# A change to a kernel

A Trainium2 kernel in Tile. Each change is traced through the code before it is run; then its result is given, and at the end why.

## The inputs

From the reference program:

~~~python
D_MODEL = 2048
BATCH = 1
SEQ = 256
DEPTH = 1
DEC_BATCH = 8
DEC_SEQ = 16
PAST_LEN = 128
CHUNK = 64
D_POOL = D_MODEL
POOL_WINDOWS = (2, 4, 8, 16)
N_POOL_GROUPS = len(POOL_WINDOWS)
POOL_GROUP = D_POOL // N_POOL_GROUPS
POOL_KEEP = max(POOL_WINDOWS) - 1
D_INNER = 2 * D_MODEL
SSD_HEAD_DIM = 64
SSD_HEADS = D_INNER // SSD_HEAD_DIM
SSD_GROUPS = 8
HEADS_PER_GROUP = SSD_HEADS // SSD_GROUPS
D_STATE = 128
CONV_W = 4
D_CONV = D_INNER + 2 * SSD_GROUPS * D_STATE
SSD_CHUNK = CHUNK
NORM_GROUP = D_INNER // SSD_GROUPS
D_FF = 4 * D_MODEL
N_BRANCH = 2
OFF_POOL = 0
OFF_Z = OFF_POOL + D_POOL
OFF_XBC = OFF_Z + D_INNER
OFF_DT = OFF_XBC + D_CONV
OFF_GATE = OFF_DT + SSD_HEADS
IN_COLS = OFF_GATE + N_BRANCH * D_MODEL
EPS = 1e-6
kernel_name = 'hybrid_pool_ssd_stream_step'
_drawn_inputs = setup_inputs
def setup_inputs(seed: int = 0) -> dict:
    key = jax.random.key(seed)
    ks = jax.random.split(key, 24)
    f32 = jnp.float32
    nrm = lambda k, shape, s: jax.random.normal(k, shape, f32) * s
    dt0 = jnp.exp(jax.random.uniform(ks[9], (DEPTH, SSD_HEADS), f32, math.log(1e-3), math.log(1e-1)))
    return {
        'x_prompt': nrm(ks[0], (BATCH, SEQ, D_MODEL), 1.0),
        'x_sample': nrm(ks[1], (DEC_BATCH, DEC_SEQ, D_MODEL), 1.0),
        'state_pool': nrm(ks[2], (DEPTH, DEC_BATCH, POOL_KEEP, D_POOL), 1.0),
        'state_conv': nrm(ks[3], (DEPTH, DEC_BATCH, CONV_W - 1, D_CONV), 1.0),
        'state_ssm': nrm(ks[4], (DEPTH, DEC_BATCH, SSD_HEADS, SSD_HEAD_DIM, D_STATE), 0.1),
        'w_in': nrm(ks[5], (DEPTH, D_MODEL, IN_COLS), D_MODEL ** -0.5),
        'pool_w': nrm(ks[6], (DEPTH, N_POOL_GROUPS, POOL_GROUP, POOL_GROUP), POOL_GROUP ** -0.5),
        'pool_scale': 1.0 + nrm(ks[7], (DEPTH, D_POOL), 0.1),
        'conv_w': nrm(ks[8], (DEPTH, CONV_W, D_CONV), CONV_W ** -0.5),
        'conv_b': nrm(ks[10], (DEPTH, D_CONV), 0.01),
        'dt_bias': dt0 + jnp.log(-jnp.expm1(-dt0)),
        'a_log': jnp.log(jax.random.uniform(ks[11], (DEPTH, SSD_HEADS), f32, 1.0, 16.0)),
        'd_skip': 1.0 + nrm(ks[12], (DEPTH, SSD_HEADS), 0.1),
        'ssd_norm': 1.0 + nrm(ks[13], (DEPTH, D_INNER), 0.1),
        'w_pool_proj': nrm(ks[14], (DEPTH, D_POOL, D_MODEL), D_POOL ** -0.5),
        'w_ssd_proj': nrm(ks[15], (DEPTH, D_INNER, D_MODEL), D_INNER ** -0.5),
        'w_out': nrm(ks[16], (DEPTH, D_MODEL, D_MODEL), D_MODEL ** -0.5),
        'g_mix_pre': 1.0 + nrm(ks[17], (DEPTH, D_MODEL), 0.1),
        'g_mix_post': 1.0 + nrm(ks[18], (DEPTH, D_MODEL), 0.1),
        'w_up': nrm(ks[19], (DEPTH, D_MODEL, D_FF), D_MODEL ** -0.5),
        'w_down': nrm(ks[20], (DEPTH, D_FF, D_MODEL), D_FF ** -0.5),
        'g_mlp_pre': 1.0 + nrm(ks[21], (DEPTH, D_MODEL), 0.1),
        'g_mlp_post': 1.0 + nrm(ks[22], (DEPTH, D_MODEL), 0.1),
    }
def setup_inputs(seed=0):
    import zlib
    import numpy as np
    out = dict(_drawn_inputs(seed))
    spreads = {}
    factors = {'conv_b': 3.425}
    for name, (base, spread) in spreads.items():
        noise = np.random.default_rng([zlib.crc32(name.encode()), seed]).standard_normal(out[name].shape)
        drawn = base * np.exp(spread * noise) if base else spread * noise
        out[name] = __import__('jax').numpy.asarray(drawn.astype(out[name].dtype))
    for name, factor in factors.items():
        out[name] = (out[name] * factor).astype(out[name].dtype)
    return out
~~~

## The kernel

This version passes the check below. Parts that the changes do not touch are left out, as marked.

~~~python
from contextlib import ExitStack, nullcontext
import concourse.bass as bass
import concourse.tile as tile
from concourse import mybir
F32 = mybir.dt.float32
F32R = mybir.dt.float32r
I32 = mybir.dt.int32
AF = mybir.ActivationFunctionType
ALU = mybir.AluOpType
PSUM = bass.MemoryType.PSUM
DRAM = bass.MemoryType.DRAM
P = 128
T = 384
TP = 256
NB = 8
# ... lines 16 to 19 left out
NH = 64
# ... lines 21 to 26 left out
V_GPRE, V_GMLP, V_PSC, V_CW, V_CB, V_NRM, V_DSK, V_DTB, V_ALOG, V_END = 0, 16, 32, 48, 240, 288, 320, 352, 353, 384
def build(ctx, tc, io):
    nc = tc.nc
    v, s, te, gp, sy = nc.vector, nc.scalar, nc.tensor, nc.gpsimd, nc.sync
    consts = ctx.enter_context(tc.tile_pool(name="consts", bufs=1))
    wpool = ctx.enter_context(tc.tile_pool(name="wpool", bufs=3))
    psum = {}
    def banks(**kinds):
        psum.pop("stack", ExitStack()).close()
        psum["stack"] = ExitStack()
        for kind, n in kinds.items():
            name = f"ps_{kind}{psum.setdefault('turn', 0)}"
            psum[kind] = psum["stack"].enter_context(tc.tile_pool(name=name, bufs=n, space=PSUM, reuse_waits="tile"))
        psum["turn"] += 1
    ctx.callback(lambda: psum["stack"].close())
    banks(mm=4, ss=4)
    dram = ctx.enter_context(tc.tile_pool(name="dram", bufs=1, space=DRAM))
    cst = consts.tile([P, 352], F32, name="cst")
    rt = consts.tile([P, 128], F32, name="rt")
    vec = consts.tile([P, V_END], F32, name="vec")
# ... lines 47 to 52 left out
    def bank(kind, name):
        return psum[kind].tile([P, 512], F32, tag=kind, name=name)
    hold = [None, None]
    def behind(ins):
        return nullcontext() if ins is None else tc.issue_after(ins.ins)
    def wfetch(src, name):
        w = wpool.tile([P, 1024], F32, tag="w", name=f"w_{name}")
        sy.dma_start(w, src)
        return w, name
    def wsplit(f):
        w, name = f
        h = wpool.tile([P, 1024], F32R, tag="wh", name=f"wh_{name}")
        l = wpool.tile([P, 1024], F32R, tag="wl", name=f"wl_{name}")
        with behind(hold[0]):
            s.activation(h, w, AF.Copy)
        with behind(hold[1]):
            v.tensor_tensor(l, w, h.bitcast(F32), ALU.subtract)
        return h, l
    def wload(src, name):
        return wsplit(wfetch(src, name))
    def mm3(out, wh, wl, xh, xl, first, last):
        te.matmul(out, wh, xh, start=first, stop=False)
        te.matmul(out, wh, xl, start=False, stop=False)
        return te.matmul(out, wl, xh, start=False, stop=last)
    def half(o, q, wl_, rhs):
        h, l = wl_
        for k in range(8):
            i = q * 8 + k
            c = slice(k * P, k * P + P)
# ... lines 82 to 84 left out
    def proj(units, rhs, name):
        o = mmtile(f"pj_{name}")[:, :T]
        for q, src in enumerate(units):
            half(o, q, ready.pop(f"{name}_{q}", None) or wload(src, f"{name}_{q}"), rhs)
        return o
    def newton(pool, ms, shape, name):
# ... lines 91 to 93 left out
        for c in (3.0, 12.0, 768.0):
# ... lines 95 to 99 left out
            v.scalar_tensor_tensor(out=y, in0=a, scalar=c, in1=y, op0=ALU.subtract, op1=ALU.mult)
        v.tensor_scalar(y, y, -1.0 / 8192.0, None, ALU.mult)
        return y
    def rms_bc(pool, sumsq, n, name, after=None, keep=None):
        st = sstile(f"st_{name}")
        for b in range(3):
            te.matmul(st[:, b * 2 : b * 2 + 2], sumsq[:, b * P : b * P + P], ones[:, :2], start=True, stop=True)
        ms = pool.tile([P, 3], F32, tag="ms", name=f"ms_{name}")
        v.tensor_scalar(ms, st[:, 0:6:2], 1.0 / n, EPS, ALU.mult, ALU.add)
        y = newton(pool, ms, [P, 3], name)
        if keep is not None:
# ... lines 111 to 115 left out
        with behind(after):
# ... lines 117 to 119 left out
    chunk = lambda nm: [[dram.tile([P, 512], F32, name=f"{nm}_scr{i}_{b}") for b in range(3)] for i in range(4)]
    pp_scr, ma_scr, gb_scr = chunk("pp"), chunk("ma"), chunk("gb")
# ... lines 122 to 125 left out
    dec_scr = dram.tile([NH, NB], F32, name="dec_scr")
    turn = [0]
    DEPTH = 4
    spare, rawp = [None], [None]
    def split4(w, name):
# ... lines 131 to 135 left out
        s.activation(h, w, AF.Copy)
        v.tensor_tensor(l, w, h.bitcast(F32), ALU.subtract)
        return h, l
    def run(items, far=8):
        units = [x for x in items if isinstance(x, tuple)]
        n = len(units)
        got, hl = [None] * n, [None] * n
        def fetch(i):
            if i < n and units[i][0]:
                got[i] = units[i][0]()
        def prep(i):
            if i < n:
                hl[i] = units[i][1](got[i])
        def begin():
            for i in range(far):
                fetch(i)
            for i in range(DEPTH):
                prep(i)
        def rest():
            i = -1
            for x in items:
                if not isinstance(x, tuple):
                    x()
                    continue
                i += 1
                _, _, mm, post, soon = x
                if mm is None:
                    continue
                fetch(i + far)
                mm(hl[i])
                if soon:
                    post()
                prep(i + DEPTH)
                if not soon:
                    post()
                hl[i] = got[i] = None
        return begin, rest
    nothing = lambda *_: None
    def token_sums(t8, sf, sh, sl, k, wait=False):
        a11, a12 = t8[:, k, :P], t8[:, 4 + k.start : 4 + k.stop, :P]
        a21, a22 = t8[:, k, P:TP], t8[:, 4 + k.start : 4 + k.stop, P:TP]
        f = [sf[:, i, :, :] for i in range(4)]
        v.tensor_tensor(f[0], a22, a21, ALU.subtract)
        v.tensor_tensor(f[3], a11, a12, ALU.subtract)
# ... lines 180 to 192 stand in the diff
        srcs = dict(zip(NAMES, src))
        def add(d, n):
            v.tensor_tensor(raw[d], raw[d], raw[n], ALU.add)
        steps = [
            ("11", True, [(0, at(0, 0)), (7, at(0, 2))], nothing),
            ("12", True, [(8, at(0, 2))], lambda: add("11", "12")),
            ("21", True, [(1, at(4, 0)), (7, at(4, 2))], nothing),
            ("22", True, [(2, sm(3)), (8, at(4, 2))], lambda: add("12", "22")),
            ("11", False, [(4, sm(0))], lambda: add("22", "11")),
            ("12", False, [(6, sm(2))], lambda: add("21", "22")),
            ("22", False, [(5, sm(1))], nothing),
            ("21", False, [(3, at(4, 1))], nothing),
        ]
        begins, ends = {7: 0, 8: 1}, {7: 2, 8: 3}
        out = []
        for j, (kd, load, uses, then) in enumerate(steps):
# ... lines 209 to 215 stand in the diff
                def prep(_, j=j, q=q, kd=kd, hc=hc, then=then):
                    hl = split4(raw[kd][:, hc], f"{nm}_{j}_{q}")
                    if q:
                        then()
                    return hl
                def mm(hl, j=j, q=q, uses=uses, outs=outs):
                    if j == 0 and q == 0:
                        t2.extend(bank(tbank, f"t2_{nm}_{i}") for i in range(2))
                    if q == 0:
                        outs += [t2[r - 7] if r >= 7 else mmtile(f"wd{nm}_{r}") for r, _ in uses]
                    wh, wl = hl
                    for k2 in range(2):
                        k = q * 2 + k2
                        c = slice(k2 * 512, k2 * 512 + 512)
                        for (r, a), o in zip(uses, outs):
                            ah, al = a(k)
                            first = k == 0 and (r < 7 or begins[r] == j)
                            fin = k == 3 and (r < 7 or ends[r] == j)
                            te.matmul(o, ah, wh[:, c], start=first, stop=False)
                            te.matmul(o, ah, wl[:, c], start=False, stop=False)
                            te.matmul(o, al, wh[:, c], start=False, stop=fin)
                def post(j=j, q=q, uses=uses, outs=outs):
                    if q == 0:
                        return
                    for (r, _), o in zip(uses, outs):
                        if r < 7 or ends[r] == j:
                            evict(r, o)
                    extra(j)
                out.append((fetch if load else None, prep, mm, post, False))
        return out
    def outward(pool, tag="ev", bufs=3):
        def go(dst, o, first, name):
            e = pool.tile([P, 512], F32, tag=tag, name=f"ev_{name}", bufs=bufs)
            s.copy(e, o)
            if first:
                gp.dma_start(dst, e)
            else:
                gp.dma_start(dst, e, accum_op=ALU.add)
        return go
    def plain_unit(src, name, lhs, o, opened, first, fin, then):
        def mm(hl):
            if opened is not None:
                o.extend(opened())
            wh, wl = hl
            for k2 in range(2):
                c = slice(k2 * 512, k2 * 512 + 512)
                for b in range(3):
                    ah, al = lhs(k2, b)
                    te.matmul(o[b], ah, wh[:, c], start=first and k2 == 0, stop=False)
                    te.matmul(o[b], ah, wl[:, c], start=False, stop=False)
                    te.matmul(o[b], al, wh[:, c], start=False, stop=fin and k2 == 1)
        return (lambda: wfetch(src, name), lambda w: split4(*w), mm, then, False)
    def moving(o, units, lhs, tail, done):
        nk = len(lhs)
        def mm(b, wh, wl, k, k2):
            t = slice(b * P, b * P + P)
            c = slice(k2 * 512, k2 * 512 + 512)
# ... lines 273 to 276 left out
        n = len(units)
        for kp in range(n - tail):
            wh, wl = wload(*units[kp])
            for k2 in range(2):
                for b in range(3):
                    mm(b, wh, wl, kp * 2 + k2, k2)
        w = [wload(*units[kp]) for kp in range(n - tail, n)]
        for b in range(3):
            for i, (wh, wl) in enumerate(w):
                for k2 in range(2):
                    mm(b, wh, wl, (n - tail + i) * 2 + k2, k2)
            done(b)
    win = io["w_in"]
    def in_units(i):
        return [win[i, 0], win[i, 1]]
    main = ExitStack()
    small = main.enter_context(tc.tile_pool(name="small", bufs=1, side="right"))
    xgp = main.enter_context(tc.tile_pool(name="xgp", bufs=1, side="right"))
# ... lines 295 to 297 left out
    pha = ExitStack()
    pa = pha.enter_context(tc.tile_pool(name="pha", bufs=2, reuse_waits="tile"))
    def xload(lo, hi):
        for k in range(lo, hi):
            x = pa.tile([P, T], F32, name=f"x{k}", bufs=1)
            sy.dma_start(x, io["xT"][k])
            xr.append(x)
    def xsplit(lo, hi):
        for k in range(lo, hi):
# ... lines 307 to 309 left out
            g1 = vec[:, V_GPRE + k : V_GPRE + k + 1]
            s.activation(h, x, AF.Copy, scale=g1)
            v.scalar_tensor_tensor(out=l, in0=x, scalar=g1, in1=h.bitcast(F32), op0=ALU.mult, op1=ALU.subtract)
            xg.append((h, l))
    gp.dma_start(vec, io["vec"])
    warm = pa.tile([P, 512], mybir.dt.bfloat16, name="warm", bufs=1)
    gp.memset(warm, 0.0)
    wt = mmtile("warm_o")
    for _ in range(NWARM):
        te.matmul(wt, warm[:, :P], warm, start=True, stop=True)
    w = wpool.tile([P, 1024], F32, tag="w", name="w_p0_0")
    h = wpool.tile([P, 1024], F32R, tag="wh", name="wh_p0_0")
    l = wpool.tile([P, 1024], F32R, tag="wl", name="wl_p0_0")
    for c in (slice(0, 512), slice(512, 1024)):
        sy.dma_start(w[:, c], win[1, 0][:, c])
        xload(len(xr), len(xr) + 4)
        s.activation(h[:, c], w[:, c], AF.Copy)
        v.tensor_tensor(l[:, c], w[:, c], h[:, c].bitcast(F32), ALU.subtract)
    w0 = h, l
# ... lines 329 to 337 left out
    half(ps, 0, w0, xg)
# ... lines 339 to 346 left out
    sy.dma_start(cst[:, :C_MASK], io["cst"][:, :C_MASK])
    sy.dma_start(cst2, io["cst"][:, C_MASK:])
# ... lines 349 to 357 left out
    s.copy(rstd, rms_bc(pa, acc, DM, "x", keep=rt[:, :3]))
    pha.close()
    def dt_phase(pb):
        ps = proj(in_units(0), xg, "dt")
        n64 = lambda nm: pb.tile([NH, T], F32, name=nm)
        dtb = vec[:NH, V_DTB : V_DTB + 1]
        alog = vec[:NH, V_ALOG : V_ALOG + 1]
        nA = pb.tile([NH, 1], F32, name="nA")
        s.activation(nA, alog, AF.Exp)
        raw, ab, e, t1, t2, q = (n64(x) for x in ("raw", "ab", "e", "t1", "t2", "q"))
        v.tensor_tensor(raw, ps[:NH], rstd[:NH], ALU.mult)
        s.activation(ab, raw, AF.Abs, bias=dtb)
        s.activation(e, ab, AF.Exp, scale=-1.0)
# ... lines 371 to 378 left out
        v.tensor_scalar(raw, raw, dtb, 0.0, ALU.add, ALU.max)
        dt, cum = n64("dt"), n64("cum")
        v.scalar_tensor_tensor(out=dt, in0=q, scalar=2.0, in1=raw, op0=ALU.mult, op1=ALU.add)
        dta, we, dtw = n64("dta"), n64("we"), n64("dtw")
        v.tensor_scalar(dta, dt, nA, -1.0, ALU.mult, ALU.mult)
        v.tensor_tensor_scan(cum, cst2[:NH, C_SCAN - C_MASK : C_SCAN - C_MASK + T], dta, 0.0, ALU.mult, ALU.add)
        sy.dma_start(cum_scr, cum)
        nb = n64("nb")
        tot = pb.tile([NH, 1], F32, name="tot")
        v.tensor_tensor(tot, cum[:, 127:128], cum[:, 255:256], ALU.add)
        v.tensor_scalar(nb[:, :P], cum[:, :P], cum[:, 127:128], -1.0, ALU.subtract, ALU.mult)
        v.tensor_scalar(we[:, :P], cum[:, :P], tot, -1.0, ALU.subtract, ALU.mult)
        v.tensor_scalar(we[:, P:TP], cum[:, P:TP], cum[:, 255:256], -1.0, ALU.subtract, ALU.mult)
        cs = cum[:, TP:].rearrange("h (b t) -> h b t", b=NB)
        last = cs[:, :, TS_ - 1 : TS_]
        v.tensor_tensor(
            we[:, TP:].rearrange("h (b t) -> h b t", b=NB), last.to_broadcast([NH, NB, TS_]), cs, ALU.subtract
        )
        s.activation(we, we, AF.Exp)
        v.tensor_tensor(dtw, dt, we, ALU.mult)
        s.activation(nb[:, TP:], cum[:, TP:], AF.Exp)
        dec = pb.tile([NH, NB], F32, name="dec")
        s.activation(dec, last.squeeze(2), AF.Exp)
        sy.dma_start(dec_scr, dec)
        sy.dma_start(decb, dec_scr.partition_broadcast(P))
        srcs = [cum[:, i * P : i * P + P] for i in range(3)] + [dt[:, i * P : i * P + P] for i in range(3)]
        srcs += [dtw[:, i * P : i * P + P] for i in range(3)] + [nb[:, :P], nb[:, TP:]]
        for r in range(2):
            part = srcs[r * 8 : r * 8 + 8]
            o = sstile(f"tk{r}")
            for i, a in enumerate(part):
                te.transpose(o[:, i * NH : i * NH + NH], a, ident[:NH, :NH])
            v.tensor_copy(
                tok[:, r * 8 : r * 8 + len(part), :].rearrange("p a h -> p (a h)"), o[:, : len(part) * NH]
            )
# ... lines 414 to 420 stand in the diff
    temp = {}
    tstack = ExitStack()
    pc1 = tstack.enter_context(tc.tile_pool(name="phc", bufs=1, reuse_waits="tile"))
    pc2 = tstack.enter_context(tc.tile_pool(name="phc2", bufs=2, reuse_waits="tile"))
    pbufs = []
    for i in range(2):
# ... lines 427 to 465 stand in the diff
        bf = pbufs[k % 2]
        pv = bf[:, 15:271]
        sv = bf[:, 271:].rearrange("p (b t) -> p b t", b=NB)
        made = []
        def scaled():
            v.tensor_tensor(pv, ps[:, :TP], rstd[:, :TP], ALU.mult)
            v.tensor_tensor(
                sv[:, :, 15:],
                ps[:, TP:].rearrange("p (b t) -> p b t", b=NB),
                rstd[:, TP:].rearrange("p (b t) -> p b t", b=NB),
                ALU.mult,
            )
        def windows():
            stg = pc2.tile([P, 9, 15], F32, tag="stg", name=f"pstg{k}")
            s.copy(stg[:, 0, :], bf[:, 256:271])
            s.copy(stg[:, 1:, :], sv[:, :, 16:])
            gp.dma_start(io["new_pool"][k], stg)
            cur, sh = bf, 1
            while sh < w:
                nx = pc2.tile([P, 519], F32, tag="win", name=f"win{k}_{sh}")
                lo = 2 * sh - 1
                v.tensor_tensor(nx[:, lo:], cur[:, lo:], cur[:, lo - sh : 519 - sh], ALU.add)
                cur, sh = nx, sh * 2
            d = pc2.tile([P, T], F32, tag="d", name=f"d{k}")
            made.append(d)
            v.scalar_tensor_tensor(
                out=d[:, :TP], in0=cur[:, 15:271], scalar=1.0 / w, in1=pv, op0=ALU.mult, op1=ALU.subtract
            )
            v.scalar_tensor_tensor(
                out=d[:, TP:].rearrange("p (b t) -> p b t", b=NB),
                in0=cur[:, 271:].rearrange("p (b t) -> p b t", b=NB)[:, :, 15:],
                scalar=1.0 / w,
                in1=sv[:, :, 15:],
                op0=ALU.mult,
                op1=ALU.subtract,
            )
            rc = cst2[:, C_RC - C_MASK + gi * 16 : C_RC - C_MASK + gi * 16 + 16]
            v.tensor_tensor(d[:, :16], cur[:, 15:31], rc, ALU.mult)
            v.tensor_tensor(d[:, :16], d[:, :16], pv[:, :16], ALU.subtract)
        def high():
            h = m1.tile([P, T], F32R, tag=f"dh{k4}", name=f"dh{k}", bufs=1)
            l = m1.tile([P, T], F32R, tag=f"dl{k4}", name=f"dl{k}", bufs=1)
            s.activation(h, made[0], AF.Copy)
            dd[gi][k4] = (h, l)
        def low():
            h, l = dd[gi][k4]
            v.tensor_tensor(l, made[0], h.bitcast(F32), ALU.subtract)
        return scaled, windows, high, low
    def map_mm(gi, hf, h, l):
        outs = []
        for n2 in range(2):
            o = bank("pl" if "pl" in psum else "mm", f"pw{gi * 4 + hf * 2 + n2}")[:, :T]
            for k in range(4):
                c = slice((n2 * 4 + k) * P, (n2 * 4 + k + 1) * P)
                mm3(o, h[:, c], l[:, c], dd[gi][k][0], dd[gi][k][1], k == 0, k == 3)
            outs.append(o)
        return outs
    def map_post(gi, hf, outs):
        for n2, o in enumerate(outs):
            n = gi * 4 + hf * 2 + n2
            ah = m1.tile([P, T], F32R, tag=f"ah{n % 8}", name=f"ah{n}")
            al = m1.tile([P, T], F32R, tag=f"al{n % 8}", name=f"al{n}")
            sc = vec[:, V_PSC + n : V_PSC + n + 1]
            s.activation(ah, o, AF.Copy, scale=sc)
            v.scalar_tensor_tensor(out=al, in0=o, scalar=sc, in1=ah.bitcast(F32), op0=ALU.mult, op1=ALU.subtract)
            A[n] = (ah, al)
    def pool_units(k):
        ps, stages = [], []
        out = []
        for q in range(2):
            def mm(hl, q=q):
                if q == 0:
                    ps.append(mmtile(f"pj_p{k}")[:, :T])
                    stages.extend(pool_post(k, ps[0]))
                half(ps[0], q, hl, xg)
            out.append((lambda q=q: wfetch(win[1 + k, q], f"p{k}_{q}"), lambda w: split4(*w), mm, nothing, False))
        return out + [lambda i=i: stages[i]() for i in range(4)]
    def map_units(gi):
        out = []
        for hf in range(2):
            outs = []
            def mm(hl, hf=hf, outs=outs):
                outs += map_mm(gi, hf, *hl)
            def post(hf=hf, outs=outs):
# ... lines 550 to 623 stand in the diff
        def keep(w, name=name):
            ready[name] = wsplit(w)
        units.append((lambda src=src, name=name: wfetch(src, name), keep, None, None, False))
    begin, rest = run(units)
    begin()
# ... lines 629 to 635 stand in the diff
    late = main.enter_context(tc.tile_pool(name="late", bufs=1, side="right"))
    tok = late.tile([P, 11, NH], F32, name="tok")
    decb = late.tile([P, NH, NB], F32, name="decb")
    with tc.tile_pool(name="phdt", bufs=1, reuse_waits="tile") as pdt:
        dt_phase(pdt)
    with tc.tile_pool(name="phd", bufs=2, reuse_waits="tile") as pd, tc.tile_pool(
        name="phd1", bufs=1, reuse_waits="tile"
    ) as pd1:
        bst = []
        for i in range(2):
            b = pd1.tile([P, 4, 2, P], F32R, name=f"bst{i}")
            gp.memset(b.bitcast(F32), 0.0)
            bst.append(b)
        cst_ = pd1.tile([P, 48, 9, 3], F32, name="cstate")
        gp.dma_start(cst_, io["state_conv"])
        cbuf = []
        for i in range(3):
            b = pd1.tile([P, 24, 19], F32, name=f"cbuf{i}")
            gp.memset(b[:, 0, :3], 0.0)
            cbuf.append(b)
        seg = lambda a: a.rearrange("p (b t) -> p b t", b=24)
        ncv = [0]
        def conv(ui, c, tag, nb):
            ps = proj(in_units(ui), xg, f"x{c}")
            b = cbuf[ncv[0] % 3]
            ncv[0] += 1
            v.tensor_tensor(b[:, :, 3:], seg(ps), seg(rstd), ALU.mult)
            s.copy(b[:, 16:, :3], cst_[:, c, 1:])
            s.copy(b[:, 1:16, :3], b[:, 0:15, 16:])
            s.copy(cst_[:, c], b[:, 15:, 16:])
            a = pd.tile([P, T], F32, tag="cacc", name=f"cacc{c}")
            w = lambda j: vec[:, V_CW + c * 4 + j : V_CW + c * 4 + j + 1]
# ... lines 668 to 673 left out
            s.activation(o, a, AF.Silu, bias=vec[:, V_CB + c : V_CB + c + 1])
            return o
        for g in range(G):
# ... lines 677 to 680 left out
            for j in range(4):
                xs.append(conv(u0 + 2 + j, g * 4 + j, "xs", 6))
# ... lines 683 to 685 left out
            for j in range(4):
# ... lines 687 to 690 left out
                zs.append(z)
# ... lines 692 to 695 left out
            s.copy(Bk.rearrange("p b n -> p (b n)"), tr[:, :TP])
            Bhl = pd.tile([P, 2, P], F32R, tag="Bhl", name=f"Bhl{g}", bufs=1)
            s.activation(Bhl[:, 0, :], tr[:, TP:T], AF.Copy)
            v.tensor_tensor(Bhl[:, 1, :], tr[:, TP:T], Bhl[:, 0, :].bitcast(F32), ALU.subtract)
            bscr = b_scr[g]
            sy.dma_start(bscr, Bhl.bitcast(F32))
            bs = bst[g % 2]
            for p4 in range(4):
                for h2 in range(2):
                    sy.dma_start(
# ... lines 706 to 709 left out
            v.tensor_tensor(
                Cm,
                CT[:, TP:].unsqueeze(1).to_broadcast([P, 2, P]),
# ... lines 713 to 716 left out
            for sb, t0, c0, n in ((0, 0, 0, 256), (1, P, 256, P), (2, TP, T, P)):
# ... lines 718 to 723 left out
            for j in range(4):
                nm = f"{g}_{j}"
                h0 = g * 8 + j * 2
                j2 = j % 2
                if j2 == 0:
                    hs = pd.tile([P, NB, 2 * P], F32, tag="hs", name=f"hs{nm}")
                    sy.dma_start(hs, io["ssm"][g * 2 + j // 2])
                    xhl = pd.tile([P, 2, 2, P], F32R, tag="xhl", name=f"xhl{nm}", bufs=1)
                cbc = pd.tile([P, 2, T], F32, tag="cbc", name=f"cbc{nm}")
                sy.dma_start(cbc, cum_scr[h0 : h0 + 2, :].partition_broadcast(P))
                tr = sstile(f"trx{nm}")
# ... lines 735 to 737 left out
                xdt = pd.tile([P, 3, P], F32, tag="xdt", name=f"xdt{nm}")
                xdw = pd.tile([P, 3, P], F32, tag="xdw", name=f"xdw{nm}")
                for o, i in ((xdt, 3), (xdw, 6)):
                    v.tensor_tensor(
                        o.rearrange("p b (h q) -> p b h q", h=2),
                        tv,
                        tok[:, i : i + 3, h0 : h0 + 2].unsqueeze(3).to_broadcast([P, 3, 2, 64]),
                        ALU.mult,
                    )
                s.activation(xhl[:, 0, j2, :], xdw[:, 2, :], AF.Copy)
                v.tensor_tensor(xhl[:, 1, j2, :], xdw[:, 2, :], xhl[:, 0, j2, :].bitcast(F32), ALU.subtract)
                E = pd.tile([P, 2, 512], F32, tag="E", name=f"E{nm}")
                for hh in range(2):
                    s.activation(
                        E[:, hh, P:TP], cbc[:, hh, P:TP], AF.Exp, bias=tok[:, 9, h0 + hh : h0 + hh + 1]
                    )
                    for b, e0 in enumerate((0, TP, T)):
                        v.tensor_scalar(
                            E[:, hh, e0 : e0 + P],
                            cbc[:, hh, b * P : b * P + P],
                            tok[:, b, h0 + hh : h0 + hh + 1],
                            0.0,
                            ALU.subtract,
# ... lines 761 to 763 left out
                s.activation(E[:, :, TP:], E[:, :, TP:], AF.Exp)
                v.tensor_tensor(E, E, cbm.unsqueeze(1).to_broadcast([P, 2, 512]), ALU.mult)
                yi = sstile(f"yi{nm}")
# ... lines 767 to 775 left out
                yis = pd.tile([P, P], F32, tag="yis", name=f"yis{nm}")
                v.tensor_tensor(
                    yis.rearrange("p (h q) -> p h q", h=2),
                    yi[:, :P].rearrange("p (h q) -> p h q", h=2),
                    tok[:, 10, h0 : h0 + 2].unsqueeze(2).to_broadcast([P, 2, 64]),
                    ALU.mult,
                )
                Y = sstile(f"Y{nm}")
                for sb, e0, c0, n in ((0, 0, 0, TP), (1, TP, P, P), (2, T, TP, P)):
# ... lines 785 to 793 left out
                te.matmul(Y[:, TP:T], yis, ident, start=False, stop=True, skip_group_check=True)
                x = xs[j]
                v.scalar_tensor_tensor(
                    out=x,
                    in0=x,
                    scalar=vec[:, V_DSK + g * 4 + j : V_DSK + g * 4 + j + 1],
# ... lines 800 to 806 left out
                else:
                    q = pd.tile([P, T], F32, tag="ysq", name=f"ysq{nm}", bufs=1)
                    s.activation(q, zs[j], AF.Square)
                    gp.tensor_tensor(ssum, ssum, q, ALU.add)
                pp = sstile(f"pp{nm}")
                for b in range(2):
                    te.matmul(pp[:, :P], xdw[:, b, :], Bk[:, b, :], start=b == 0, stop=b == 1)
                pe = pd.tile([P, P], F32, tag="pe", name=f"pe{nm}")
                s.copy(pe, pp[:, :P])
                gp.dma_start(io["new_ssm_p"][g * 4 + j], pe)
                if j2 == 1:
                    qd = g * 2 + j // 2
                    xscr = x_scr[qd]
                    sy.dma_start(xscr, xhl.bitcast(F32))
                    xst = pd.tile([P, 4, 2 * P], F32R, tag="xst", name=f"xst{nm}", bufs=1)
                    for p4 in range(4):
                        sy.dma_start(
# ... lines 824 to 826 left out
                    v.tensor_tensor(
                        hs.rearrange("p b (h q) -> p b h q", h=4),
                        hs.rearrange("p b (h q) -> p b h q", h=4),
                        decb[:, h0 - 2 : h0 + 2, :]
                        .rearrange("p h b -> p b h")
                        .unsqueeze(3)
                        .to_broadcast([P, NB, 4, 64]),
                        ALU.mult,
                    )
                    for r in range(4):
                        su = sstile(f"su{nm}_{r}")
# ... lines 838 to 841 left out
                    gp.dma_start(io["new_ssm_s"][qd], hs)
            def finish(after, g=g, zs=zs, ssum=ssum):
                bc = rms_bc(pd, ssum, 512, f"g{g}", after)
                for j in range(4):
                    i = g * 4 + j
                    v.scalar_tensor_tensor(
                        out=zs[j], in0=zs[j], scalar=vec[:, V_NRM + i : V_NRM + i + 1], in1=bc, op0=ALU.mult, op1=ALU.mult
                    )
                    gp.dma_start(a_scr[i], zs[j])
            if g == G - 1:
                finish(None)
        gp.dma_start(io["new_conv"], cst_)
    for nb in range(2):
        o = [mmtile(f"gb{nb}_{b}") for b in range(3)]
        def gated(b):
            t = late.tile([P, 512], F32, tag="gbt", name=f"gbt{nb}_{b}", bufs=2)
            s.activation(t, o[b], AF.Sigmoid, scale=rt[:, b : b + 1])
# ... lines 859 to 862 left out
    mp = mpool.enter_context(tc.tile_pool(name="mp", bufs=1, side="right", reuse_waits="tile"))
    ms_ = []
    with tc.tile_pool(name="phe", bufs=1, reuse_waits="tile") as pe1, tc.tile_pool(name="phe2", bufs=2, reuse_waits="tile") as pe2:
# ... lines 866 to 874 left out
        def merge_pair(p, sink):
            def load(r):
                a = pe2.tile([P, 512], F32, tag="sv", name=f"sv{p}_{r}", bufs=4)
                gp.dma_start(a, seven[p][r])
                return a
# ... lines 880 to 913 left out
        for nb in range(4):
# ... lines 915 to 939 left out
    res = ctx.enter_context(tc.tile_pool(name="res", bufs=1, reuse_waits="tile"))
# ... lines 941 to 944 left out
    x1_pool = x1_hold.enter_context(tc.tile_pool(name="x1p", bufs=1, reuse_waits="tile"))
# ... lines 946 to 962 left out
    with tc.tile_pool(name="phf", bufs=1, side="right", reuse_waits="tile") as pf, tc.tile_pool(
        name="phf2", bufs=2, side="right", reuse_waits="tile"
    ) as pf2:
        hm = pf.tile([P, 3, DM], F32, name="hm")
        st = pf.tile([P, 3, 4], F32, name="st1")
        ys = []
        for nb in range(4):
# ... lines 970 to 996 left out
    pga = pga_hold.enter_context(tc.tile_pool(name="pga", bufs=1, side="right", reuse_waits="tile"))
    xs2 = []
    for k in range(KD):
# ... lines 1000 to 1004 left out
        g1 = vec[:, V_GMLP + k : V_GMLP + k + 1]
# ... lines 1006 to 1008 left out
    with tc.tile_pool(name="phn", bufs=1, side="right", reuse_waits="tile") as pn, tc.tile_pool(
        name="phn2", bufs=2, side="right", reuse_waits="tile"
    ) as pn2:
        st = pn.tile([P, 3, 4], F32, name="st2")
# ... lines 1013 to 1025 left out
    pg = ctx.enter_context(tc.tile_pool(name="phg", bufs=1, reuse_waits="tile"))
    t8 = pg.tile([P, 8, T], F32, name="t8")
    sf = pg.tile([P, 4, 2, P], F32, name="sf")
    sh = pg.tile([P, 4, 4, P], F32R, name="sh")
    sl = pg.tile([P, 4, 4, P], F32R, name="sl")
    raws = ExitStack()
    rawp[0] = raws.enter_context(tc.tile_pool(name="phr", bufs=4, reuse_waits="tile"))
# ... lines 1033 to 1050 left out
    def up_units(c8, hh, skip=0):
        out = []
        for f8 in range(skip, 8):
            f = c8 * 8 + f8
            ps = []
            for q in range(2):
# ... lines 1057 to 1060 left out
                def post(f=f, f8=f8, q=q, ps=ps):
                    if q:
                        hh.append(up_evict(f, ps[0]))
# ... lines 1064 to 1067 left out
    def down_units(c8, p, hh):
        nm = f"{c8}_{p}"
# ... lines 1070 to 1083 left out
    def begin_last():
        raws.close()
        fin = ctx.enter_context(tc.tile_pool(name="fin", bufs=1, reuse_waits="tile"))
        for p in range(2):
            ac.append([fin.tile([P, 512], F32, name=f"ac{p}_{i}") for i in range(9)])
# ... lines 1089 to 1099 left out
    def enter_last():
# ... lines 1101 to 1103 left out
        lp = ctx.enter_context(tc.tile_pool(name="lastp", bufs=1, side="right", reuse_waits="tile"))
        tail["lp2"] = ctx.enter_context(tc.tile_pool(name="lastp2", bufs=2, side="right", reuse_waits="tile"))
# ... lines 1106 to 1132 left out
    def last_units(hh):
        out = []
        for nb in range(4):
# ... lines 1136 to 1145 left out
            for kp in range(4):
# ... lines 1147 to 1159 left out
                def post(nb=nb, kp=kp, o=o):
                    if nb < 2 and kp == 1:
                        merge(nb)
                    if nb < 3 and kp == 3:
                        last_done(nb, range(3), o)
# ... lines 1165 to 1182 left out
    units = up_units(0, hs_[0], 1)
# ... lines 1184 to 1189 left out
    fetch, prep, mm, post, soon = last[0]
# ... lines 1191 to 1198 left out
    begin, rest = run(units)
# ... lines 1200 to 1208 left out
    same = (i[:, None] // TS_) == (i[None, :] // TS_)
# ... lines 1210 to 1235 left out
def kernel(**inputs):
# ... lines 1237 to 1248 left out
    vec = np.zeros((P, V_END), np.float32)
# ... lines 1250 to 1293 left out
    io = {k: nc.dram_tensor(k, x.shape, F32, kind="ExternalInput").ap() for k, x in d.items()}
    for k, shp in outs.items():
        io[k] = nc.dram_tensor(k, shp, F32, kind="ExternalOutput").ap()
# ... lines 1297 to 1314 left out
~~~

## The check

Each version is built for the chip and then run in the instruction-level simulator with its race detector on. The run must end, and the outputs must be finite and agree with the reference within bounds. A version can fail by a data race, a semaphore race, a deadlock, NaN or inf, wrong values, a read of memory that it has not written, or a refusal by the build. The simulator fills memory that was never written with NaN and refuses most reads of bytes that still belong to an earlier tile. Tile gives a tile its slot at its first write; tiles of one tag take their slots in the order in which the code first writes them, while other ready work may be reordered; a deadlock over slots is found when the kernel is built.

## Change 1, to the kernel above

~~~diff
--- before.py
+++ after.py
@@ -180,13 +180,12 @@
         v.tensor_tensor(f[3], f[3], f[0], ALU.add)
         v.tensor_tensor(f[2], a11, a21, ALU.subtract)
         v.scalar_tensor_tensor(out=f[1], in0=f[0], scalar=-1.0, in1=a11, op0=ALU.mult, op1=ALU.subtract)
+        if wait:
+            return
         s.activation(sh[:, :, k, :], sf, AF.Copy)
-        low = lambda: v.tensor_tensor(sl[:, :, k, :], sf, sh[:, :, k, :].bitcast(F32), ALU.subtract)
-        if wait:
-            return low
-        low()
+        v.tensor_tensor(sl[:, :, k, :], sf, sh[:, :, k, :].bitcast(F32), ALU.subtract)
     NAMES = ("11", "12", "22", "21")
-    def fast_units(nm, src, tok, sums, tbank, evict, extra=nothing):
+    def fast_units(nm, src, tok, sums, tbank, evict, extra=nothing, ahead=None):
         raw, t2 = {}, []
         at = lambda k0, b: lambda k: tok(k0 + k, b)
         sm = lambda i: lambda k: [sums[0][:, i, k, :], sums[1][:, i, k, :]]
@@ -209,7 +208,9 @@
             outs = []
             for q in range(2):
                 hc = slice(q * 1024, q * 1024 + 1024)
-                def fetch(kd=kd, q=q, hc=hc):
+                def fetch(j=j, kd=kd, q=q, hc=hc):
+                    if j == 0 and q == 0 and ahead is not None:
+                        ahead()
                     if q == 0:
                         raw[kd] = rawp[0].tile([P, 2048], F32, tag="raw", name=f"raw{nm}_{kd}")
                     sy.dma_start(raw[kd][:, hc], srcs[kd][:, hc])
@@ -414,7 +415,7 @@
     m1_hold = ExitStack()
     m1 = m1_hold.enter_context(tc.tile_pool(name="m1", bufs=1, reuse_waits="tile"))
     spare[0] = m1
-    m1_away = outward(m1, bufs=2)
+    m1_away = outward(m1, bufs=3)
     dd = [[None] * 4 for _ in range(4)]
     A = [None] * KD
     xsum = [m1.tile([P, 4, 4, P], F32R, name=f"xs{i}") for i in "hl"]
@@ -427,39 +428,57 @@
         b = pc1.tile([P, 519], F32, name=f"pbuf{i}")
         gp.memset(b[:, :15], 0.0)
         pbufs.append(b)
-    def begin_half(kb):
-        temp["pst"] = pc1.tile([P, 8, NB, 15], F32, tag="pst", name=f"pst{kb}")
-        gp.dma_start(temp["pst"], io["state_pool"][:, kb * 8 : kb * 8 + 8])
-        st = ExitStack()
-        px = st.enter_context(tc.tile_pool(name=f"px{kb}", bufs=1, reuse_waits="tile"))
-        x8 = px.tile([P, 8, T], F32, name=f"x8_{kb}")
-        sf = px.tile([P, 4, 2, P], F32, name=f"xsf{kb}")
-        gp.dma_start(x8, io["xT"][kb * 8 : kb * 8 + 8].rearrange("k p t -> p k t"))
-        def scale(ks):
-            for k in ks:
-                g1 = vec[:, V_GPRE + kb * 8 + k : V_GPRE + kb * 8 + k + 1]
-                s.activation(x8[:, k, :], x8[:, k, :], AF.Copy, scale=g1)
-        def open_raw():
-            st.close()
-            temp["raws"] = ExitStack()
-            rawp[0] = temp["raws"].enter_context(tc.tile_pool(name=f"m1r{kb}", bufs=4, reuse_waits="tile"))
-        lows = []
-        sums = lambda lo: lows.append(token_sums(x8, sf, *xsum, slice(lo, lo + 2), wait=True))
-        return [
-            lambda: scale((0, 4)),
-            lambda: scale((1, 5)),
-            lambda: sums(0),
-            lambda: (lows[0](), scale((2, 6))),
-            lambda: scale((3, 7)),
-            lambda: sums(2),
-            lambda: (lows[1](), open_raw()),
+    rawp[0] = tstack.enter_context(tc.tile_pool(name="m1r", bufs=4, reuse_waits="tile"))
+    def x_sums(kb):
+        parts = []
+        def load():
+            for i in range(2):
+                t = rawp[0].tile([P, 2048], F32, tag="raw", name=f"x4_{kb}_{i}")
+                x4 = t[:, : 4 * T].rearrange("p (k t) -> p k t", k=4)
+                sf = t[:, 4 * T :].rearrange("p (i k t) -> p i k t", i=4, k=1)
+                for hf in range(2):
+                    k0 = kb * 8 + hf * 4 + i * 2
+                    sy.dma_start(x4[:, hf * 2 : hf * 2 + 2, :], io["xT"][k0 : k0 + 2].rearrange("k p t -> p k t"))
+                parts.append((x4, sf))
+        def scale(i):
+            for hf in range(2):
+                for k in range(2):
+                    c = V_GPRE + kb * 8 + hf * 4 + i * 2 + k
+                    x = parts[i][0][:, hf * 2 + k, :]
+                    s.activation(x, x, AF.Copy, scale=vec[:, c : c + 1])
+        def sums(i, k):
+            x4 = parts[i][0]
+            a11, a12 = x4[:, k, :P], x4[:, 2 + k, :P]
+            a21, a22 = x4[:, k, P:TP], x4[:, 2 + k, P:TP]
+            f = [parts[k][1][:, j, 0, :] for j in range(4)]
+            v.tensor_tensor(f[0], a22, a21, ALU.subtract)
+            v.tensor_tensor(f[3], a11, a12, ALU.subtract)
+            v.tensor_tensor(f[3], f[3], f[0], ALU.add)
+            v.tensor_tensor(f[2], a11, a21, ALU.subtract)
+            v.scalar_tensor_tensor(out=f[1], in0=f[0], scalar=-1.0, in1=a11, op0=ALU.mult, op1=ALU.subtract)
+        def high(i, k):
+            s.activation(xsum[0][:, :, i * 2 + k, :], parts[k][1][:, :, 0, :], AF.Copy)
+        def low(i, k):
+            o = slice(i * 2 + k, i * 2 + k + 1)
+            v.tensor_tensor(xsum[1][:, :, o, :], parts[k][1], xsum[0][:, :, o, :].bitcast(F32), ALU.subtract)
+        both = lambda f, i: lambda: (f(i, 0), f(i, 1))
+        return load, [
+            lambda: scale(0),
+            lambda: (scale(1), both(sums, 0)()),
+            both(high, 0),
+            both(low, 0),
+            both(sums, 1),
+            both(high, 1),
+            both(low, 1),
         ]
-    def end_half():
-        temp["raws"].close()
-        rawp[0] = None
     def history(k):
+        if k > 15:
+            return
+        if k % 2 == 0:
+            temp["pst"] = pc2.tile([P, 2, NB, 15], F32, tag="pst", name=f"pst{k}")
+            gp.dma_start(temp["pst"], io["state_pool"][:, k : k + 2])
         sv = pbufs[k % 2][:, 271:].rearrange("p (b t) -> p b t", b=NB)
-        s.copy(sv[:, :, :15], temp["pst"][:, k % 8])
+        s.copy(sv[:, :, :15], temp["pst"][:, k % 2])
     def pool_post(k, ps):
         gi, k4 = k // 4, k % 4
         w = WINDOWS[gi]
@@ -550,74 +569,101 @@
                 map_post(gi, hf, outs)
             out.append((lambda hf=hf: wfetch(io["pool_w"][gi, hf], f"pw{gi}_{hf}"), lambda w: split4(*w), mm, post, True))
         return out
-    def gate_units(kb):
-        fast = []
+    def fast_gates(kb, ahead=None):
+        out = []
         for p in range(3):
-            fast += fast_units(
+            out += fast_units(
                 f"f{kb}_{p}",
                 [io["w_fast"][kb, p, i] for i in range(4)],
                 lambda k, b: [y[:, b * P : b * P + P] for y in xg[kb * 8 + k]],
                 xsum,
                 "t2",
                 lambda r, o, p=p: m1_away(seven[p][r], o, kb == 0, f"f{kb}_{p}_{r}"),
+                ahead=ahead if p == 0 else None,
             )
-        slow = []
+        return out
+    def pool_products(kb):
+        out = []
+        def drain(nb, o, b):
+            m1_away(pp_scr[nb][b], o[b], kb == 0, f"pp{kb}_{nb}_{b}")
         for nb in range(4):
             o = []
             for kp in range(4):
-                def post(nb=nb, kp=kp, o=o):
-                    if kp == 3:
-                        for b in range(3):
-                            m1_away(pp_scr[nb][b], o[b], kb == 0, f"pp{kb}_{nb}_{b}")
-                slow.append(
-                    plain_unit(
-                        io["w_pp"][nb, kb * 4 + kp],
-                        f"pp{kb}_{nb}_{kp}",
-                        lambda k2, b, kp=kp: [y[:, b * P : b * P + P] for y in A[kb * 8 + kp * 2 + k2]],
-                        o,
-                        (lambda nb=nb: [bank("pl", f"pp{kb}_{nb}_{b}") for b in range(3)]) if kp == 0 else None,
-                        kp == 0,
-                        kp == 3,
-                        post,
-                    )
+                u = plain_unit(
+                    io["w_pp"][nb, kb * 4 + kp],
+                    f"pp{kb}_{nb}_{kp}",
+                    lambda k2, b, kp=kp: [y[:, b * P : b * P + P] for y in A[kb * 8 + kp * 2 + k2]],
+                    o,
+                    (lambda nb=nb: [bank("pl", f"pp{kb}_{nb}_{b}") for b in range(3)]) if kp == 0 else None,
+                    kp == 0,
+                    kp == 3,
+                    nothing,
                 )
-        return fast, slow
-    def spread(fast, slow):
-        n, m = len(fast), len(slow)
-        out = []
-        for i, u in enumerate(slow):
-            out += fast[n * i // m : n * (i + 1) // m] + [u]
+                out.append((2.3, u, [lambda nb=nb, o=o, b=b: drain(nb, o, b) for b in range(3)] if kp == 3 else []))
         return out
-    def pool_items(ks, extra, maps):
-        out = []
-        w0 = h0 = l0 = nothing
+    def pool_groups(ks):
+        out, late_ = [], []
         for k in ks:
             q0, q1, s1, s2, s3, s4 = pool_units(k)
-            out += [q0, w0] + extra[:1]
-            out += maps.get(k, [])
-            out += [q1, h0, s1, lambda k=k: k < 15 and history(k + 1), l0] + extra[1:2]
-            extra = extra[2:]
-            w0, h0, l0 = s2, s3, s4
-        return out + extra, [w0, h0, l0]
-    def half_items(kb, ks, extra, maps):
-        out, rest = pool_items(ks, extra, maps)
-        fast, slow = gate_units(kb)
-        out += fast[:1] + rest[:1] + fast[1:2] + rest[1:2] + fast[2:3] + rest[2:] + fast[3:8]
-        return out + map_units(2 * kb + 1) + spread(fast[8:], slow)
-    FIRST = 4
-    for f in begin_half(0):
-        f()
+            out.append((1, q0, [lambda f=late_[:1]: [g() for g in f]]))
+            out.append((1, q1, [lambda f=late_[1:2], g=s1, k=k: ([h() for h in f], g(), history(k + 1)), *late_[2:]]))
+            late_ = [s2, s3, s4]
+        return out, late_
+    def weave(fast, fill):
+        out, queue, credit = [], [], 0
+        fast = list(fast)
+        def put(u):
+            out.append(u)
+            if queue:
+                out.append(queue.pop(0))
+        for weight, u, tasks in fill:
+            credit += weight
+            if u is None:
+                queue += tasks
+            while credit >= 1 and fast:
+                put(fast.pop(0))
+                credit -= 1
+            if u is not None:
+                put(u)
+                queue += tasks
+        for u in fast:
+            put(u)
+        return out + queue
+    def with_maps(gi):
+        return [(1, u, []) for u in map_units(gi)]
+    def mixed(a, b):
+        out = []
+        for x, y in zip(a, b):
+            out += [x, y]
+        return out + a[len(b) :] + b[len(a) :]
+    FIRST = 6
+    load0, sums0 = x_sums(0)
+    load0()
     history(0)
     for k in range(FIRST):
         ps = early[k] if k < 3 else proj(in_units(1 + k), xg, f"p{k}")
         for f in pool_post(k, ps):
             f()
         history(k + 1)
-    units = half_items(0, range(FIRST, 8), [], {FIRST + 1: map_units(0)})
-    units += [end_half]
-    second = []
-    lazy = lambda i: lambda: (second.extend(begin_half(1) + [lambda: history(8)]) if i == 0 else None, second[-1]() if i == 0 else None, second[i]())
-    units += half_items(1, range(8, 16), [lazy(i) for i in range(7)], {13: map_units(2)})
+        if k == 4:
+            for hf in range(2):
+                map_post(0, hf, map_mm(0, hf, *wload(io["pool_w"][0, hf], f"pw0_{hf}")))
+    for f in sums0:
+        f()
+    head, after = pool_groups(range(FIRST, 8))
+    units = [x for _, u, tasks in head for x in [u, *tasks]]
+    load1, sums1 = x_sums(1)
+    fast0, fast1 = fast_gates(0), fast_gates(1, load1)
+    tiles, after1 = pool_groups(range(8, 12))
+    tiles2, after2 = pool_groups(range(12, 16))
+    pp0, pp1 = pool_products(0), pool_products(1)
+    split = mixed(tiles, pp0[:8])
+    split[-1][2].extend(after1)
+    tiles2[-1][2].extend(after2)
+    tiles2[0][2][:0] = sums1
+    fill = [(6, None, after)] + with_maps(1) + split + pp0[8:] + with_maps(2) + tiles2 + [(6, None, [])] + with_maps(3) + pp1
+    total = sum(w for w, _, _ in fill)
+    units += weave(fast0 + fast1, [(w * 96 / total, u, t) for w, u, t in fill])
     turn[0] = -sum(isinstance(u, tuple) for u in units) % DEPTH
     turn[0] = -len(units) % DEPTH
     for name, src in (("dt_0", win[0, 0]), ("dt_1", win[0, 1]), ("x32_0", win[17, 0])):
@@ -629,7 +675,6 @@
     with tc.manual_schedule():
         banks(mm=3, t2=2, pl=3)
         rest()
-    end_half()
     tstack.close()
     m1_hold.close()
     banks(mm=4, ss=4)
~~~

### Trace

1. The diff, hunk by hunk.
 - `token_sums`: with `wait=True` it now returns before writing `sh`/`sl`.
 - `fast_units`: new `ahead`, called in the fetch of unit j=0, q=0, before that unit's `raw` tile.
 - `m1_away`: staging bufs go from 2 to 3, +2048 B per partition.
 - `begin_half`/`end_half` and pools `px`, `m1r{kb}` go. One pool `m1r` (tag `raw`, bufs=4) stays open, and `x_sums(kb)` takes two `raw` tiles for x and scratch.
 - `history`: `pst` becomes two tiles of 2 rows in `pc2`.
 - Unit order: `fast_gates`, `pool_products`, `pool_groups`, `weave`; FIRST=6; map 0 moves into the k==4 trip; `end_half()` is removed.

2. Space. The old peak of the half pools was `m1r` at 4*8192 = 32768 B, above `px` at 12288+4096. `m1r` is the same size now. `pst` goes from 3840 B to 2*960 = 1920 B and staging adds 2048 B, so growth is 128 B. No total can be formed; closed as small.

3. `token_sums` with `wait`: does a later caller take the old returned closure? The later calls are in lines left out. No verdict rests on it.

4. `x_sums` arithmetic. `x4` is 4*384 = 1536 columns and `sf` is the remaining 512 = 4*1*128. Part i holds tiles i*2+k in places 0..1 and 4+i*2+k in places 2..3, so `a12 = x4[:, 2 + k]` is the old `t8[4+k]`. `sums(i, k)` writes the scratch of `parts[k]`; `high(i, k)` and `low(i, k)` read that scratch before `sums(1, ..)` overwrites it. Values and coverage are right, and each byte is written before it is read. All operands are SBUF tensors on ACT or VectorE.

5. FIRST loop at k=4: `high()` writes tag `dh0` (bufs=1) while `dd[0][0]` is still to be read by `map_mm(0, ..)`, coded later. Is that a slot cycle? The loop stands outside `tc.manual_schedule()`, and map 0's loads, splits and matmuls need nothing of tile 4's `dh`. Other ready work may be moved ahead, so the map can run and release the slot. Closed.

6. Positions in `weave`. Weights: 6 + 2 + 8 + 8*2.3 + 8*2.3 + 2 + 8 + 6 + 2 + 16*2.3 = 107.6, so the factor is 96/107.6 = 0.8922. Fast units placed by cumulative weight:
 - 6 → 5; after `with_maps(1)` (8) → 7; after `split` (34.4) → 30; after `pp0[8:]` (52.8) → 47; after `with_maps(2)` (54.8) → 48.
 - `tiles2[0]` (55.8 → 49.78) places `fast1[0]`, then q0 of k=12, then queues `sums1` (7 tasks).
 - The next entries reach 50.68, 51.57, 52.46, 53.35, so each places exactly one fast unit first.
 The three drains of `pp0[15]` are popped by `fast0[47]` and the two map units, so the queue is empty when `sums1` enters.

7. Does `sums1` overwrite `xsum` while `fast0` needs it? All 48 units of `fast0` are coded before `fast1[0]`, hence before `high(0, ..)`. Is it ready for `fast1`? The first `sm` use is step j=3, unit `fast1[6]`. Let p be the unit index of `fast1[0]`:
 - p: `fast1[0]`; p+1: q0 of 12;
 - p+2: `fast1[1]`, then `scale(0)`; p+3: q1 of 12, then `scale(1)` and sums 0;
 - p+4: `fast1[2]`, then high 0; p+5: q0 of 13, then low 0;
 - p+6: `fast1[3]`, then sums 1; p+7: q1 of 13, then high 1;
 - p+8: `fast1[4]`, then low 1.
 `fast1[6]` comes later, so the values arrive in code order. That leaves the slots.

8. Slots of tag `raw` around p. `rest` does `fetch(i + far)` with far=8, `mm`, then `prep(i + DEPTH)` with DEPTH=4.
 - At i=p-8, `fetch(p)` calls `load1`: first writes of `x4_1_0` and `x4_1_1`, then raw `f1_0_11`. At i=p-4, `fetch(p+4)` (`fast1[2]`) first writes `f1_0_12`. The four tiles of `f0_2` precede them.
 - The `f0_2` tiles are finished with in the preps of `fast0[41]`, `[43]`, `[45]`, `[47]`, none of which needs the new tiles. So the four slots pass to `x4_1_0`, `x4_1_1`, `f1_0_11`, `f1_0_12`.
 - At i=p, `fetch(p+8)` is `fast1[4]`: j=2, q=0, kd "21", a new tile, the fifth. It needs one of those four released.

9. Which of the four can be released first?
 - `f1_0_11` is read again by step 4 (`fast1[8]` and `[9]`) and by `add("22", "11")`; `f1_0_12` by step 5. Both are later than `fast1[4]`.
 - `x4_1_0` holds x part 0 and scratch 0. Scratch 0 is read last by `low(1, 0)`. `x4_1_1` likewise by `low(1, 1)`.
 So the DMA of `f1_0_21` on the sync queue must wait for low 1.

10. Does low 1 wait for that DMA? `prep(p+8)` runs at i=p+4, after that unit's `mm`, and calls `split4(raw["21"][:, hc], ..)`. Its printed lines are `s.activation(h, w, AF.Copy)` and `v.tensor_tensor(l, w, ...)`. These stand on ACT and VectorE before the task that follows unit p+4, high 0. Code order on ACT is therefore: split of `f1_0_21`, high 0, high 1. On VectorE: subtract of the split, low 0, sums 1, low 1. The Trainium skill's PSUM page says the ScalarE and VectorE queues are strict FIFO. The region is under `with tc.manual_schedule():`, so the code's order is the queues' order.
 The cycle: the split on ACT waits for the DMA of `f1_0_21`; the DMA waits for a `raw` slot; the slot waits for low 1; low 1 needs high 1, which is behind the split on ACT, and low 1 is also behind the split's subtract on VectorE.

11. Could a different interleaving free it? `sums1` enters the queue only after q0 of 12, and `put` pops one task per unit. Low 1 is the seventh task and follows the seventh unit, `fast1[4]`, whose prep came four units earlier. Rounding near the exact 48 moves only `fast0[47]` by one place. The count is fixed.
 For comparison, the first half has no such cycle: `sums0` is coded before `begin()`, so the slots of `x4_0_*` come back without help from `f0_0`.

12. Other places, briefly. `history(k+1)` stays in queue order behind the windows of k-1. Maps 2 rewrite `ah0..3` after all of `pp0`. These add no earlier fault.

13. Weighing: values, coverage and space close or stay small. The slot cycle of steps 8 to 10 holds on every schedule that keeps code order per engine, and needs no timing. The forecast is a deadlock over the `raw` slots, found when the kernel is built.

Verdict before the run: it deadlocks (chance of passing: 6 in 100).

### Result

The version deadlocked.

~~~text
DeadlockException: Deadlock detected!
Tile wh_f0_2_1_0_2354 (needed by I-2356, InstActivation from kernel.py::67) is waiting for a slot of tag 'wh' of pool 'wpool' (bufs=3); all of that tag's slots are held by wh_f0_2_0_0_2294, wh_pp0_2_0_2267, wh_pp0_2_1_2322.
Tile pp0_2_2_2335 (needed by I-2342, InstMatmult from kernel.py::265) is waiting for a slot of tag 'pl' of pool 'ps_pl1' (bufs=3); all of that tag's slots are held by pp0_1_2_1941, pp0_2_0_2333, pp0_2_1_2334.
Tile w_pp0_3_1_2508 (needed by I-2509, InstDMACopy from kernel.py::60) is waiting for a slot of tag 'w' of pool 'wpool' (bufs=3); all of that tag's slots are held by w_pp0_2_2_2298, w_pp0_2_3_2361, w_pp0_3_0_2446.
If the tiles on a line above must be live at the same time, raise bufs= for their tag or give some of them another tag.
  line 1342, in kernel: with tile.TileContext(nc) as tc, ExitStack() as ctx:
~~~

## Trying a fix

The message shows another cycle than step 10's. `pp0_2_2` waits for a `pl` bank that `pp0_1_2` holds until its third drain. `weave` queues three drains after `pp0_1_3`; two fast units pop two, and `put` pops the third only after the unit of `pp0_2_0`. That unit's matmuls wait, and `prep(i + 4)`, the split of `f0_2_1_0`, waits on ACT for `wh_pp0_2_0`, ahead of the drain copy. The queued drains of `pool_products` set it off; `pp0_3_0` and the first unit of `map_units(2)` meet the same slip. Draining in the unit's `post` serves every opener. Behind it stand step 10's `raw` cycle and, since `sums1` delays `scaled`, four `mm` banks at tile 14's q0. Queuing `sums1` at `pp0[14]` cures both.

~~~diff
--- before.py
+++ after.py
@@ -585,6 +585,7 @@
     def pool_products(kb):
         out = []
-        def drain(nb, o, b):
-            m1_away(pp_scr[nb][b], o[b], kb == 0, f"pp{kb}_{nb}_{b}")
+        def drain(nb, o):
+            for b in range(3):
+                m1_away(pp_scr[nb][b], o[b], kb == 0, f"pp{kb}_{nb}_{b}")
         for nb in range(4):
             o = []
@@ -598,7 +599,7 @@
                     kp == 0,
                     kp == 3,
-                    nothing,
+                    (lambda nb=nb, o=o: drain(nb, o)) if kp == 3 else nothing,
                 )
-                out.append((2.3, u, [lambda nb=nb, o=o, b=b: drain(nb, o, b) for b in range(3)] if kp == 3 else []))
+                out.append((2.3, u, []))
         return out
     def pool_groups(ks):
@@ -661,5 +662,5 @@
     split[-1][2].extend(after1)
     tiles2[-1][2].extend(after2)
-    tiles2[0][2][:0] = sums1
+    pp0[14][2].extend(sums1)
     fill = [(6, None, after)] + with_maps(1) + split + pp0[8:] + with_maps(2) + tiles2 + [(6, None, [])] + with_maps(3) + pp1
     total = sum(w for w, _, _ in fill)
~~~

Each `pl` bank is now drained before the next opener. With `fast1[0]` at p, `pp0[14]` stands at p-7: `load1` runs at step p-8, the seven tasks follow p-6 to p, and high 0 follows `fast0[45]`, the last reader of `xsum`. Low 1 precedes the split at step p+4, so `raw` slots return. The item count falls by 24, leaving `turn` unchanged modulo 4, and space is unchanged. The main risk is a slot wait in left-out lines. Chance of passing: 80 in 100.

The patched version passed the check.

The run confirms that both edits together pass the check; the patched version was not run on a chip. The drain edit cures the fault shown. It gives up spreading a chunk's three copies over later units. The move of `sums1` starts those tasks earlier; the `raw` and `mm` waits that it addresses appeared in no message, so its need is not proven by a run. `weave` could instead empty its queue before a unit that opens banks.

## Why change 1 failed

The rule is about order. Under `tc.manual_schedule()` each engine keeps the code's order, and the Trainium skill's PSUM page gives ScalarE and VectorE as strict FIFO. The unit that needs the bank holds up the split of the unit four places later, so the copy that frees the bank must stand on ACT ahead of that split. A task placed after the unit comes behind the split; a `post` of an earlier unit comes ahead of it. Before the change the `post` of the kp=3 unit made all three copies, so every bank had its copy in place before the next opener.

Two further rules come from the count and were not shown by a message. The task that last reads a `raw` tile must precede the split whose data waits for that tile's slot. A queue that delays `scaled` must not hold two pool banks of tag `mm` while a fast unit holds the third and a new tile opens.

On a chip. The build stops while the instructions are being ordered, so no program exists and nothing reaches a chip.

The trace in hindsight. The outcome was reached by a wrong cause: step 13 forecasts "a deadlock over the `raw` slots", while the message names `wh`, `pl` and `w`, much earlier in the unit order. Step 12 is false: "These add no earlier fault". Its remarks on `history` and on `ah0..3` hold, but it never counts units against the drains of `pp0_1`. Maps 2 have the same fault: by step 6's own count at most one drain of `pp0[15]` stands before the first map unit, whose `map_mm` takes two of the three `pl` banks.

Steps 6 to 10 recount correctly, but the `raw` cycle they describe was never reached, as the build stopped sooner. The trace also leaves out what step 7's queue does to `scaled` of tile 12 and the `mm` banks. The patched version has neither cycle, since `sums1` is queued at `pp0[14]`, and low 1 follows `fast1[0]`. Step 3 left the callers of `token_sums` open; the patched version keeps that hunk and passes, so no caller fails on it.

To carry over. When a weaver pops one deferred task per unit in a manually ordered stream, count the units between the task that frees a PSUM bank and the unit that reopens that tag, at every group boundary, and check which split stands ahead of the late task on its queue.
